# A change to a kernel

A Trainium2 kernel in Tile for eight cores. Each change is traced through the code before it is run; then its result is given, and at the end why.

## The inputs

From the reference program:

~~~python
D_MODEL = 1024
BATCH = 1
SEQ = 512
DEPTH = 1
MIX_WIDTH = D_MODEL
ATT_WIDTH = MIX_WIDTH // 2
ATT_HEAD_DIM = 64
ATT_HEADS = ATT_WIDTH // ATT_HEAD_DIM
ROT_DIM = ATT_HEAD_DIM // 4
ROPE_THETA = 500000.0
MOBA_BLOCK = 256
MOBA_TOPK = 3
Q_CHUNK = 128
MLSTM_WIDTH = MIX_WIDTH - ATT_WIDTH
MLSTM_HEADS = 4
MLSTM_HEAD_DIM = MLSTM_WIDTH // MLSTM_HEADS
MLSTM_CHUNK = 64
CONV_WIDTH = 4
NORM_EPS = 1e-6
IN_SPLITS = (ATT_WIDTH,) * 4 + (MLSTM_WIDTH,) * 5 + (MLSTM_HEADS,) * 2
kernel_name = 'hybrid_moba_mlstm_block'
_drawn_inputs = setup_float32
def setup_float32(seed: int = 0) -> dict:
    key = jax.random.key(0)
    ks = jax.random.split(key, 12)
    f32 = jnp.float32
    nrm = lambda k, shape: jax.random.normal(k, shape, f32)
    in_cols = sum(IN_SPLITS)
    return {
        'x': nrm(ks[0], (BATCH, SEQ, D_MODEL)),
        'pre_norm_g': 1.0 + 0.05 * nrm(ks[1], (DEPTH, D_MODEL)),
        'w_in': nrm(ks[2], (DEPTH, D_MODEL, in_cols)) * D_MODEL ** -0.5,
        'mlstm_i_bias': 0.1 * nrm(ks[3], (DEPTH, MLSTM_HEADS)),
        'mlstm_f_bias': jnp.linspace(3.0, 6.0, MLSTM_HEADS, dtype=f32)[None, :] + 0.01 * nrm(ks[4], (DEPTH, MLSTM_HEADS)),
        'conv_w': nrm(ks[5], (DEPTH, CONV_WIDTH, 2 * MLSTM_WIDTH)) * CONV_WIDTH ** -0.5,
        'conv_b': 0.01 * nrm(ks[6], (DEPTH, 2 * MLSTM_WIDTH)),
        'attn_out_g': 1.0 + 0.05 * nrm(ks[7], (DEPTH, ATT_WIDTH)),
        'mlstm_out_g': 1.0 + 0.05 * nrm(ks[8], (DEPTH, MLSTM_WIDTH)),
        'w_out': nrm(ks[9], (DEPTH, MIX_WIDTH, D_MODEL)) * MIX_WIDTH ** -0.5,
        'post_norm_g': 1.0 + 0.05 * nrm(ks[10], (DEPTH, D_MODEL)),
    }
def setup_float32(seed=0):
    import zlib
    import numpy as np
    out = dict(_drawn_inputs(seed))
    spreads = {}
    factors = {'mlstm_i_bias': 200.0, 'conv_b': 8.0, 'mlstm_out_g': 12.237, 'attn_out_g': 3.435}
    for name, (base, spread) in spreads.items():
        noise = np.random.default_rng([zlib.crc32(name.encode()), seed]).standard_normal(out[name].shape)
        drawn = base * np.exp(spread * noise) if base else spread * noise
        out[name] = jnp.asarray(drawn.astype(out[name].dtype))
    for name, factor in factors.items():
        out[name] = (out[name] * factor).astype(out[name].dtype)
    return out
def setup_inputs():
    return {k: jnp.asarray(v).astype(jnp.bfloat16) for k, v in setup_float32(0).items()}
~~~

## The kernel

This version passes the check below. Parts that the changes do not touch are left out, as marked.

~~~python
import numpy as np
import concourse.bass as bass
from concourse.replica_groups import get_cc_xor_peer_info
from concourse import mybir
F32 = mybir.dt.float32
BF = mybir.dt.bfloat16
A = mybir.AluOpType
AF = mybir.ActivationFunctionType
X = mybir.AxisListType.X
EPS = 1e-6
BIG = 1e30
def input_shard_spec():
    return {}
def _rope_tables():
# ... lines 15 to 18 left out
    cos, sin = np.cos(ang).T, np.sin(ang).T
# ... lines 20 to 35 left out
def _body(tc, ins, outs):
    nc = tc.nc
    x = ins["x"][0]
    w_in = ins["w_in"][0]
    w_out = ins["w_out"][0]
    out = outs[0][0]
    g = nc.gpsimd
    V = nc.vector
    S = nc.scalar
    T = nc.tensor
    from contextlib import ExitStack
    with ExitStack() as es:
        P = es.enter_context(tc.sbuf_pool(name="main", bufs=1))
        PS = es.enter_context(tc.psum_pool(name="psum", bufs=1))
        def sb(shape, dt, name):
            return P.tile(shape, dt, name=name)
        def bank(i, shape, dt=F32):
            return PS.tile(shape, dt, name=f"b{i}")
        xt = sb([128, 4, 1024], BF, "xt")
        xv = x.rearrange("(t p) d -> p t d", p=128)
        wt = sb([128, 8, 642], BF, "wt")
        wv = w_in.rearrange("(k p) c -> p k c", p=128)
        rope = sb([128, 1152], BF, "rope")
        ropeD = nc.inline_tensor(_rope_tables(), name="rope_tab")
        wo = sb([128, 8, 1024], BF, "wo")
        prg = sb([8, 128], BF, "prg")
        prm = sb([12, 128], BF, "prm")
        pbias = sb([128, 2], BF, "pbias")
        pfg = sb([128, 8], F32, "pfg")
        pf = sb([128, 12], F32, "pf")
        gB = sb([128, 512], BF, "gB")
        xres = sb([128, 512], BF, "xres")
        nc.sync.dma_start(out=xt[:, 0, :], in_=xv[:, 0, :])
        nc.sync.dma_start(out=xt[:, 1, :], in_=xv[:, 1, :])
        nc.sync.dma_start(out=prg[:], in_=ins["pre_norm_g"][0].rearrange("(k p) -> k p", p=128))
        for t in range(2, 4):
            nc.sync.dma_start(out=xt[:, t, :], in_=xv[:, t, :])
        warm = sb([128, 512], BF, "warm")
        V.memset(warm[:], 0.0)
        onet = sb([128, 1], F32, "onet")
        epst = sb([128, 1], F32, "epst")
        tmp1 = sb([128, 1], F32, "tmp1")
        V.memset(onet[:], 1.0)
        V.memset(epst[:], EPS)
        S.activation(tmp1[:], onet[:], AF.Sqrt)
        idf = sb([128, 128], F32, "idf")
        idb = sb([128, 128], BF, "idb")
        onesf = sb([128, 128], F32, "onesf")
        g.memset(idf[:], 0.0)
        g.affine_select(out=idf[:], in_=idf[:], compare_op=A.not_equal, fill=1.0, base=0, pattern=[[-1, 128]], channel_multiplier=1)
        V.tensor_copy(idb[:], idf[:])
        g.memset(onesf[:], 1.0)
        pid = nc.partition_id()
        j4 = pid % 4
        base = pid * 128 + (pid // 4) * 1536
        def ldw(gi, pos):
            nc.sync.dma_start(out=wt[:, :, pos * 128 : pos * 128 + 128], in_=wv[:, :, bass.ds(base + 512 * gi, 128)])
        ldw(2, 4)
        with nc.allow_non_contiguous_dma(reason="gate columns"):
            nc.sync.dma_start(out=wt[:, :, 640:641], in_=wv[:, :, bass.ds(4608 + j4, 1)])
            nc.sync.dma_start(out=wt[:, :, 641:642], in_=wv[:, :, bass.ds(4612 + j4, 1)])
        ldw(1, 1)
        ldw(0, 0)
        nc.sync.dma_start(out=rope[:], in_=ropeD[:, :])
        ldw(3, 2)
        nc.sync.dma_start(out=wt[:, :, 384:512], in_=wv[:, :, bass.ds(j4 * 128 + 4096, 128)])
        row = lambda ap, n: ap.rearrange("(o p) -> o p", o=n)
        c4 = bass.ds(j4 * 128, 128)
        cw = ins["conv_w"][0].rearrange("j (w c) -> (j w) c", w=2)
        g.dma_start(out=prm[2:10, :], in_=cw[:, c4])
        g.dma_start(out=prm[10:12, :], in_=row(ins["conv_b"][0], 2)[:, c4])
        with nc.allow_non_contiguous_dma(reason="small params"):
            g.dma_start(out=pbias[:, 0:1], in_=ins["mlstm_i_bias"][0, bass.ds(j4, 1)].partition_broadcast(128))
            g.dma_start(out=pbias[:, 1:2], in_=ins["mlstm_f_bias"][0, bass.ds(j4, 1)].partition_broadcast(128))
        g.dma_start(out=prm[0:1, :], in_=row(ins["attn_out_g"][0, c4], 1))
        g.dma_start(out=prm[1:2, :], in_=row(ins["mlstm_out_g"][0, c4], 1))
        wov = w_out.rearrange("(k p) c -> p k c", p=128)
        for q in range(4):
            nc.sync.dma_start(out=wo[:, 2 * q : 2 * q + 2, :], in_=wov[:, 2 * q : 2 * q + 2, :])
        for h in range(2):
            nc.sync.dma_start(out=gB[64 * h : 64 * h + 64, :], in_=ins["post_norm_g"][0, 512 * h : 512 * h + 512].partition_broadcast(64))
            nc.sync.dma_start(out=xres[64 * h : 64 * h + 64, :], in_=x[bass.ds(pid * 64, 64), 512 * h : 512 * h + 512])
        L = sb([128, 128], F32, "L")
        send = sb([128, 8, 130], BF, "send")
        recv = sb([128, 8, 130], BF, "recv")
        def dummies(wp, n):
            for _ in range(n):
                T.matmul(wp[:], warm[:, 0:128], warm[:], start=True, stop=True)
        hT = sb([128, 8, 512], BF, "hT")
        ssA = sb([128, 4], F32, "ssA")
        ssB = sb([128, 4], F32, "ssB")
        lnv = sb([128, 4], F32, "lnv")
        rstd = sb([128, 4], F32, "rstd")
        dgx = sb([128, 4, 128], BF, "dgx")
        junk = sb([128, 512], BF, "junk")
        junk2 = sb([128, 512], BF, "junk2")
        pgp = bank(4, [128, 8], BF)
        wp7 = bank(5, [128, 512])
        dummies(wp7, 6)
        T.transpose(pgp[:], prg[:], idb[0:8, 0:8])
        def stats(t):
            c = slice(t, t + 1)
            S.activation(junk[:], xt[:, t, 0:512], AF.Square, accum_out=ssA[:, c])
            V.tensor_tensor_reduce(junk2[:], xt[:, t, 512:1024], xt[:, t, 512:1024], 1.0 / 1024, EPS, A.mult, A.add, ssB[:, c])
        def root(t):
            c = slice(t, t + 1)
            S.activation(lnv[:, c], ssA[:, c], AF.Sqrt, scale=1.0 / 1024, bias=ssB[:, c])
        def scale(t):
            c = slice(t, t + 1)
            V.reciprocal(rstd[:, c], lnv[:, c])
            V.tensor_scalar(dgx[:, t, :], idb[:], rstd[:, c], None, A.mult)
        def transp(t, tp):
            for k in range(8):
                T.matmul(tp[k // 2][:, k % 2, (t % 2) * 128 : (t % 2) * 128 + 128], xt[:, t, k * 128 : k * 128 + 128], dgx[:, t, :], start=True, stop=True)
        def evac(hf, tp):
            def one(k, eng):
                o = hT[:, k, 256 * hf : 256 * hf + 256]
                i = tp[k // 2][:, k % 2, :]
                if eng is S:
                    S.activation(o, i, AF.Copy, scale=pfg[:, k : k + 1])
                else:
                    eng.tensor_scalar(o, i, pfg[:, k : k + 1], None, A.mult)
            def pair(q, eng):
                o = hT[:, 2 * q : 2 * q + 2, 256 * hf : 256 * hf + 256]
                eng.tensor_tensor(o, tp[q][:], pfg[:, 2 * q : 2 * q + 2].unsqueeze(2).to_broadcast([128, 2, 256]), A.mult)
            one(0, S)
            pair(1, V)
            one(1, S)
            one(4, S)
            pair(3, V)
            one(5, S)
        def projv(vp, hf, nv):
            for t2 in range(2):
                t = 2 * hf + t2
                for k in range(8):
                    T.matmul(vp[:, t2, 0:nv], hT[:, k, t * 128 : t * 128 + 128], wt[:, k, 512 : 512 + nv], start=k == 0, stop=k == 7)
        tp0 = [bank(q, [128, 2, 256]) for q in range(4)]
        stats(0)
        root(0)
        stats(1)
        scale(0)
        root(1)
        transp(0, tp0)
        dummies(wp7, 2)
        stats(2)
        scale(1)
        root(2)
        transp(1, tp0)
        dummies(wp7, 1)
        V.tensor_copy(pfg[:], pgp[:])
        stats(3)
        scale(2)
        root(3)
        scale(3)
        evac(0, tp0)
        tp1 = [bank(4 + q, [128, 2, 256]) for q in range(4)]
        transp(2, tp1)
        transp(3, tp1)
        evac(1, tp1)
        def params(i):
            pfp = bank(i, [128, 12], BF)
            T.transpose(pfp[:], prm[:], idb[0:12, 0:12])
            V.tensor_copy(pf[:], pfp[:])
        korder = (0, 2, 3, 1, 4, 6, 7, 5)
        def proj_T(ps, c0, lo=0, hi=8):
            for n in range(lo, hi):
                k = korder[n]
                T.matmul(ps, wt[:, k, c0 : c0 + 128], hT[:, k, :], start=n == 0, stop=n == 7)
        def attn_arm():
            with tc.sbuf_pool(name="attn", bufs=1) as ap:
                N = lambda shape, dt, name: ap.tile(shape, dt, name=name)
                msk = N([128, 512], F32, "msk")
# ... lines 208 to 216 stand in the diff
                S.activation(tmp1[:], onet[:], AF.Tanh)
                qb = [N([128, 512], BF, f"qb{w}") for w in range(2)]
# ... lines 219 to 225 stand in the diff
                        T.matmul(vp[:, t, :], hT[:, k, t * 128 : t * 128 + 128], wt[:, k, 512:640], start=k == 0, stop=k == 7)
# ... lines 227 to 238 stand in the diff
                V.tensor_tensor(t1[0][:], qb[0][:], rope[:, 0:512], A.mult)
# ... lines 240 to 253 stand in the diff
                nm, rl = (N([128, 4, 2], F32, n) for n in ("nm", "rl"))
                O = N([128, 4, 128], BF, "O")
                ssq = N([128, 4], F32, "ssq")
# ... lines 257 to 269 stand in the diff
                    S.activation(p[:, 0:w], sm[:, 0:w], AF.Exp, scale=-1.0, bias=nm[:, i, h : h + 1])
                    ps_[n] = p
                def trans(n):
                    i, h = order[n]
                    ptp = bank((3, 6)[n % 2], [128, 4, 128], BF)
                    p = ps_[n]
                    for jb in range(i + 1):
                        T.transpose(ptp[:, jb, :], p[:, jb * 128 : jb * 128 + 128], idb[:])
                    pT = N([128, 4, 128], BF, f"pT{n % 2}")
                    if n in (3, 5):
                        S.activation(pT[:, 0 : i + 1, :], ptp[:, 0 : i + 1, :], AF.Copy)
                    else:
                        V.tensor_copy(pT[:, 0 : i + 1, :], ptp[:, 0 : i + 1, :])
                    pTs[n] = pT
# ... lines 284 to 290 stand in the diff
                    ov = ops[i][:].rearrange("p (h d) -> p h d", h=2)
                    V.reciprocal(rl[:, i, :].unsqueeze(2), ov[:, :, 64:65])
                    V.tensor_tensor(
# ... lines 294 to 344 stand in the diff
                trans(5)
                pv(4)
                transO(2)
                trans(6)
# ... lines 349 to 368 stand in the diff
                U = N([128, 128], F32, "U")
                tri = N([128, 128], F32, "tri")
                zero = N([128, 1], F32, "zero")
                bias2 = N([128, 2], F32, "bias2")
                vS = N([128, 4, 129], BF, "vS")
                onesb = N([128, 512], BF, "onesb")
                ub, dg = {}, {}
                for pos in (1, 0):
                    ub[pos] = N([128, 515], BF, f"ub{pos}")
                    dg[pos] = N([128, 5, 128], BF, f"dg{pos}")
                gh = N([128, 1], F32, "gh")
                g.tensor_copy(bias2[:], pbias[:])
                g.affine_select(out=U[:], in_=onesf[:], compare_op=A.is_ge, fill=0.0, base=0, pattern=[[1, 128]], channel_multiplier=-1)
                g.memset(zero[:], 0.0)
                g.memset(ub[1][:, 0:3], 0.0)
# ... lines 384 to 389 stand in the diff
                    )
                gp = N([128, 2, 4], F32, "gp")
                sp = N([128, 4], F32, "sp")
                vraw = N([128, 4, 128], F32, "vraw")
                vsum = N([128, 4], F32, "vsum")
                nvm = N([128, 4], F32, "nvm")
                S.activation(tmp1[:], onet[:], AF.Softplus)
                vps = [bank(b, [128, 2, 130]) for b in range(2)]
                projv(vps[0], 0, 130)
                params(3)
                taps(1)
                g.memset(tri[:], BIG)
# ... lines 402 to 407 stand in the diff
                        gp[:, :, 2 * b : 2 * b + 2], vps[b][:, :, 128:130].rearrange("p t w -> p w t"), bias2[:].unsqueeze(2).to_broadcast([128, 2, 2]), A.add
                    )
                S.activation(sp[:], gp[:, 1, :], AF.Softplus, scale=-1.0)
                S.activation(tmp1[:], onet[:], AF.Tanh)
                kps = bank(4, [128, 512])
                cum = N([128, 4], F32, "cum")
                V.tensor_tensor_scan(cum[:, 0:3], onesf[:, 0:3], sp[:, 0:3], 0.0, A.mult, A.add)
                for k in range(8):
                    if k == 4:
                        sm = bank(6, [128, 16])
                        T.matmul(sm[:, 0:4], U[:], sp[:], start=True, stop=False)
                        T.matmul(sm[:, 1:4], onesf[:], cum[:, 0:3], start=False, stop=True)
                    proj_T(kps[:], 128, k, k + 1)
                acol, Bc = N([128, 4], F32, "acol"), N([128, 4], F32, "Bc")
                V.tensor_tensor(acol[:], gp[:, 0, :], sm[:, 0:4], A.add)
                V.tensor_copy(Bc[:], sm[:, 0:4])
                for t in range(4):
                    S.activation(vraw[:, t, :], vps[t // 2][:, t % 2, 0:128], AF.Copy, accum_out=vsum[:, t : t + 1])
                g.tensor_scalar(nvm[:], vsum[:], -1.0 / 128, None, A.mult)
                g.tensor_tensor(vS[:, :, 0:128], vraw[:], nvm[:].unsqueeze(2).to_broadcast([128, 4, 128]), A.add)
                S.activation(ub[1][:, 3:515], kps[:], AF.Copy)
                aB = bank(7, [128, 512])
                for t in range(4):
                    T.matmul(aB[:, t * 128 : t * 128 + 128], acol[:, t : t + 1].to_broadcast([128, 128]), idf[:], start=True, stop=True)
                qps = bank(2, [128, 512])
                proj_T(qps[:], 0)
                Mr = N([128, 512], F32, "Mr")
                V.tensor_tensor_scan(Mr[:], aB[:], zero[:, 0:1].to_broadcast([128, 512]), 0.0, A.max, A.max)
                th, r, cps = {}, {}, {}
# ... lines 437 to 449 stand in the diff
                def off(j):
                    S.activation(E[:, j, 128 : 512 - 128 * j], Mr[:, (j + 1) * 128 :], AF.Exp, scale=-1.0, bias=acol[:, j : j + 1])
# ... lines 452 to 515 stand in the diff
                    else:
                        V.tensor_scalar(hm[:, t, :], nps[t][:, 0:128], c[:, t : t + 1], None, A.mult)
                    T.transpose(tps[t // 2][:, (t % 2) * 128 : (t % 2) * 128 + 128], hm[:, t, :], idb[:])
                for b in range(2):
                    V.tensor_tensor(
                        send[:, 4 * b : 4 * b + 4, 0:64],
                        tps[b][:].rearrange("p (d t) -> p d t", d=4),
                        G[:, 256 * b : 256 * b + 256].rearrange("p (d t) -> p d t", d=4),
                        A.mult,
                    )
                dummies(bank(4, [128, 512]), 7)
        with tc.If(pid < 4) as cmp:
            attn_arm()
        with cmp.Else():
            mlstm_arm()
# ... lines 531 to 538 stand in the diff
            cc.wait_inc(rsem, 16, acquire=[recv[:]])
# ... lines 540 to 546 stand in the diff
        def outp(ps, lhs, k0):
            for k in range(k0, k0 + 4):
                for h in range(2):
# ... lines 550 to 556 stand in the diff
        S.activation(ra[:], sr[:], AF.Sqrt, scale=1.0 / 512, bias=epst[:, 0:1])
        V.reciprocal(ra2[:], ra[:])
        S.activation(yms[:], ya[:], AF.Copy, scale=ra2[:, 0:1])
        sy = sb([128, 2], F32, "sy")
        yj = sb([128, 512], F32, "yj")
        sm2 = bank(3, [128, 2])
        for h in range(2):
            sl = slice(256 * h, 256 * h + 256)
            V.tensor_tensor(y[:, sl], ym[:, sl], yms[:, sl], A.add)
            S.activation(yj[:, sl], y[:, sl], AF.Square, accum_out=sy[:, h : h + 1])
            T.matmul(sm2[:, 0:1], L[:], sy[:, h : h + 1], start=h == 0, stop=h == 1)
        V.tensor_tensor(yg[:], y[:], gB[:], A.mult)
        rb, rb2 = sb([128, 1], F32, "rb"), sb([128, 1], F32, "rb2")
        S.activation(rb[:], sm2[:, 0:1], AF.Sqrt, scale=1.0 / 1024, bias=epst[:, 0:1])
        V.reciprocal(rb2[:], rb[:])
        mine = sb([128, 512], BF, "mine")
        V.scalar_tensor_tensor(mine[:], yg[:], rb2[:, 0:1], xres[:], A.mult, A.add)
        every = sb([128, 7, 512], BF, "every")
        total = 0
        with tc.collective(replica_groups=[list(range(8))], shared_outs=[every[:]], sems=1) as cc:
            (rsem,) = cc.sems
            for arm in tc.SwitchCoreId([mybir.EngineType.Pool], n=128):
                rank = arm.logical % 8
                if rank:
                    peer = get_cc_xor_peer_info(arm.logical, rank, node_id_4=arm.node_id_4)
                    cc.remote_dma(
                        every[:, rank - 1, :], mine[:], remote_sem=rsem, pid=peer.peer_pid, routing_id=peer.peer_routing_id, dma_engine_mask=peer.peer_dma_mask
                    )
                else:
                    cc.wait_entry_barrier(synchronizes=[every[:]])
                    total = sum(bin(get_cc_xor_peer_info(arm.logical + r, r, node_id_4=arm.node_id_4).peer_dma_mask).count("1") for r in range(1, 8))
                    cc.wait_inc(rsem, total, acquire=[every[:]])
        ov = out.rearrange("(r t) (h c) -> h t r c", r=8, h=2)
        with tc.If(pid == 0):
            for h in range(2):
                nc.sync.dma_start(out=ov[h][:, 0, :], in_=mine[64 * h : 64 * h + 64, :])
            for h in range(2):
                nc.sync.dma_start(out=ov[h][:, 1:8, :], in_=every[64 * h : 64 * h + 64, :, :])
~~~

## The check

Each version is built for the chip and then run in the instruction-level simulator with its race detector on. The run must end, and the outputs must be finite and agree with the reference within bounds. A version can fail by a data race, a semaphore race, a deadlock, NaN or inf, wrong values, a read of memory that it has not written, or a refusal by the build. The simulator fills memory that was never written with NaN and refuses most reads of bytes that still belong to an earlier tile. Tile gives a tile its slot at its first write; tiles of one tag take their slots in the order in which the code first writes them, while other ready work may be reordered; a deadlock over slots is found when the kernel is built. The race detector takes semaphore waits and drains, with what follows from them, as order. Queue order serves between TensorE's matmuls and transposes, except in the row-tile case below; on another engine it does not order a compute instruction's write after an earlier compute instruction's read, whatever the distance. It also counts as data races, when nothing orders them, two engines on one PSUM bank and 32-partition quadrant, reads included; two matmuls from different row tiles of one tiling mode into one bank and quadrant; and two Pool instructions in which different Q7 cores both read or both write the same 16 partitions, the cores being counted from each operand's start partition. A wait on an engine's compute instruction covers its earlier compute instructions. Most reads of SBUF or PSUM bytes last written under another tensor's name are refused, padding included.

## Change 1, to the kernel above

~~~diff
--- before.py
+++ after.py
@@ -208,9 +208,6 @@
                 g.memset(msk[:], 0.0)
                 g.affine_select(out=msk[:, 384:512], in_=msk[:, 384:512], compare_op=A.is_ge, fill=-BIG, base=0, pattern=[[-1, 128]], channel_multiplier=1)
                 gh = N([128, 1], F32, "gh")
-                qh = [N([128, 512], BF, f"qh{h}") for h in range(2)]
-                for h in range(2):
-                    g.memset(qh[h][64 * (1 - h) : 64 * (1 - h) + 64, :], 0.0)
                 g.memset(send[:, :, 128:130], 0.0)
                 vS = N([128, 4, 2, 65], BF, "vS")
                 g.memset(vS[:, :, :, 64:65], 1.0)
@@ -219,7 +216,8 @@
                 t1 = [N([128, 512], BF, f"t1{w}") for w in range(2)]
                 t2 = [N([128, 512], BF, f"t2{w}") for w in range(2)]
                 kr = N([128, 512], BF, "kr")
-                vp = bank(4, [128, 4, 128])
+                qr = N([128, 512], BF, "qr")
+                vp = bank(0, [128, 4, 128])
                 def vproj(lo, hi):
                     for m in range(lo, hi):
                         t, k = m // 8, m % 8
@@ -227,12 +225,12 @@
                 vproj(0, 16)
                 params(6)
                 g.tensor_scalar(gh[:], pf[:, 0:1], 0.5, None, A.mult)
-                kps = bank(0, [128, 512])
+                kps = bank(1, [128, 512])
                 proj_T(kps[:], 128)
                 S.activation(qb[0][:], kps[:], AF.Copy)
                 qps = bank(2, [128, 512])
                 proj_T(qps[:], 0, 0, 4)
-                rk = bank(1, [128, 512])
+                rk = bank(3, [128, 512])
                 T.matmul(rk[:], rope[:, 1024:1152], qb[0][:], start=True, stop=True)
                 proj_T(qps[:], 0, 4, 8)
                 S.activation(qb[1][:], qps[:], AF.Copy, scale=0.125)
@@ -240,14 +238,12 @@
                 V.tensor_tensor(t2[0][:], rk[:], rope[:, 512:1024], A.mult)
                 V.tensor_tensor(kr[:], t1[0][:], t2[0][:], A.add)
                 vproj(16, 26)
-                rq = bank(3, [128, 512])
+                rq = bank(5, [128, 512])
                 T.matmul(rq[:], rope[:, 1024:1152], qb[1][:], start=True, stop=True)
                 vproj(26, 32)
                 V.tensor_tensor(t1[1][:], qb[1][:], rope[:, 0:512], A.mult)
                 V.tensor_tensor(t2[1][:], rq[:], rope[:, 512:1024], A.mult)
-                for h in range(2):
-                    sl = slice(64 * h, 64 * h + 64)
-                    V.tensor_tensor(qh[h][sl, :], t1[1][sl, :], t2[1][sl, :], A.add)
+                V.tensor_tensor(qr[:], t1[1][:], t2[1][:], A.add)
                 S.activation(vS[:, :, :, 0:64], vp[:].rearrange("p t (h d) -> p t h d", h=2), AF.Copy)
                 thz, thm, azc, mzc = (N([128, 512], F32, n) for n in ("thz", "thm", "azc", "mzc"))
                 gz = N([128, 512], F32, "gz")
@@ -257,13 +253,13 @@
                 oj = N([128, 128], F32, "oj")
                 order = [(i, h) for i in (3, 2, 1, 0) for h in range(2)]
                 ps_, pTs, ops, tps = {}, {}, {}, {}
+                sv = send[:, :, 128:130].bitcast(F32).rearrange("p (t h) f -> p t h f", h=2)
+                g.memset(send[:, :, 128:130].bitcast(F32), 0.0)
                 def score(n):
                     i, h = order[n]
                     w = 128 * (i + 1)
-                    sps = bank(n % 2, [128, 512])
-                    if n >= 5:
-                        dummies(sps, 2)
-                    T.matmul(sps[:, 0:w], qh[h][:, i * 128 : i * 128 + 128], kr[:, 0:w], start=True, stop=True)
+                    sps = bank(1 + n % 2, [128, 512])
+                    T.matmul(sps[:, 0:w], qr[64 * h : 64 * h + 64, i * 128 : i * 128 + 128], kr[64 * h : 64 * h + 64, 0:w], start=True, stop=True)
                     sm = N([128, 512], F32, f"sm{n % 2}")
                     V.tensor_tensor_reduce(sm[:, 0:w], sps[:, 0:w], msk[:, 512 - w : 512], -1.0, 3.0e38, A.add, A.min, nm[:, i, h : h + 1])
                     p = N([128, 512], BF, f"p{n % 3}")
@@ -284,7 +280,7 @@
                 def pv(n):
                     i, h = order[n]
                     if h == 0:
-                        ops[i] = bank((5, 2)[i % 2], [128, 130])
+                        ops[i] = bank((5, 0)[i % 2], [128, 130])
                     for jb in range(i + 1):
                         T.matmul(ops[i][:, 65 * h : 65 * h + 65], pTs[n][:, jb, :], vS[:, jb, h, :], start=jb == 0, stop=jb == i)
                 def scaleO(i):
@@ -294,51 +290,57 @@
                         O[:, i, :].rearrange("p (h d) -> p h d", h=2), ov[:, :, 0:64], rl[:, i, :].unsqueeze(2).to_broadcast([128, 2, 64]), A.mult
                     )
                     S.activation(oj[:], O[:, i, :], AF.Square, accum_out=ssq[:, i : i + 1])
+                    for hh in range(2):
+                        sl = slice(64 * hh, 64 * hh + 64)
+                        S.activation(sv[sl, i, hh, :], ssq[sl, i : i + 1], AF.Copy)
                 def transO(i):
                     if i % 2:
                         tps[i // 2] = bank((4, 7)[i // 2], [128, 256], BF)
                     T.transpose(tps[i // 2][:, (i % 2) * 128 : (i % 2) * 128 + 128], O[:, i, :], idb[:])
-                sv = send[:].rearrange("p (t h) f -> p t h f", h=2)
                 def finish(b):
-                    V.scalar_tensor_tensor(
+                    V.tensor_tensor(
                         send[:, 4 * b : 4 * b + 4, 0:64],
                         tps[b][:].rearrange("p (d t) -> p d t", d=4),
-                        gh[:, 0:1],
                         gz[:, 256 * b : 256 * b + 256].rearrange("p (d t) -> p d t", d=4),
-                        A.mult,
                         A.mult,
                     )
                 azp = bank(7, [128, 512])
-                proj_T(azp[:], 256, 0, 2)
+                mzp = bank(4, [128, 512])
+                one2 = N([128, 1], F32, "one2")
+                g.memset(one2[:], 1.0)
+                th1z, th1m = N([128, 512], F32, "th1z"), N([128, 512], F32, "th1m")
+                mz = lambda lo: proj_T(mzp[:], 384, lo, lo + 2)
+                proj_T(azp[:], 256, 0, 4)
                 score(0)
                 score(1)
-                proj_T(azp[:], 256, 2, 8)
+                proj_T(azp[:], 256, 4, 8)
+                score(2)
                 S.activation(thz[:], azp[:], AF.Tanh, scale=0.5)
+                g.tensor_scalar(th1z[:], thz[:], 1.0, gh[:, 0:1], A.add, A.mult)
+                trans(0)
                 S.activation(azc[:], azp[:], AF.Copy)
-                g.tensor_scalar(thz[:], thz[:], 1.0, None, A.add)
-                g.tensor_tensor(gz[:], thz[:], azc[:], A.mult)
-                score(2)
-                trans(0)
-                mzp = bank(4, [128, 512])
-                proj_T(mzp[:], 384, 0, 4)
+                g.tensor_tensor(gz[:], th1z[:], azc[:], A.mult)
+                mz(0)
                 score(3)
                 trans(1)
                 pv(0)
-                proj_T(mzp[:], 384, 4, 8)
+                mz(2)
                 score(4)
-                S.activation(thm[:], mzp[:], AF.Tanh, scale=0.5)
-                S.activation(mzc[:], mzp[:], AF.Copy)
-                g.tensor_scalar(thm[:], thm[:], 1.0, None, A.add)
-                g.tensor_tensor(send[:, :, 64:128], thm[:].rearrange("p (d t) -> p d t", d=8), mzc[:].rearrange("p (d t) -> p d t", d=8), A.mult)
                 trans(2)
                 pv(1)
                 scaleO(3)
+                mz(4)
                 score(5)
                 trans(3)
                 pv(2)
+                mz(6)
+                S.activation(thm[:], mzp[:], AF.Tanh, scale=0.5)
+                g.tensor_scalar(th1m[:], thm[:], 1.0, one2[:, 0:1], A.add, A.mult)
+                score(6)
                 transO(3)
-                score(6)
                 trans(4)
+                S.activation(mzc[:], mzp[:], AF.Copy)
+                g.tensor_tensor(send[:, :, 64:128], th1m[:].rearrange("p (d t) -> p d t", d=8), mzc[:].rearrange("p (d t) -> p d t", d=8), A.mult)
                 pv(3)
                 scaleO(2)
                 score(7)
@@ -349,20 +351,14 @@
                 pv(5)
                 scaleO(1)
                 trans(7)
+                finish(1)
                 pv(6)
                 transO(1)
-                finish(1)
                 pv(7)
                 scaleO(0)
                 transO(0)
-                for h in range(2):
-                    sl = slice(64 * h, 64 * h + 64)
-                    V.tensor_copy(sv[sl, :, h, 128:129], ssq[sl, :].unsqueeze(2))
-                for h in range(2):
-                    sl = slice(64 * h, 64 * h + 64)
-                    V.tensor_tensor(sv[sl, :, h, 129:130], ssq[sl, :].unsqueeze(2), sv[sl, :, h, 128:129], A.subtract)
                 finish(0)
-                dummies(bank(0, [128, 512]), 4)
+                dummies(bank(2, [128, 512]), 6)
         def mlstm_arm():
             with tc.sbuf_pool(name="ml", bufs=1) as ap:
                 N = lambda shape, dt, name: ap.tile(shape, dt, name=name)
@@ -384,6 +380,9 @@
                 g.memset(ub[0][:, 0:3], 0.0)
                 g.memset(onesb[:], 1.0)
                 g.memset(vS[:, :, 128:129], 1.0)
+                g.memset(send[:, :, 64:130], 0.0)
+                mh = N([128, 1], F32, "mh")
+                g.memset(mh[:], -0.5)
                 def taps(pos):
                     g.tensor_tensor(
                         dg[pos][:], idf[:].unsqueeze(1).to_broadcast([128, 5, 128]), pf[:, 2 + pos : 12 : 2].unsqueeze(2).to_broadcast([128, 5, 128]), A.mult
@@ -402,6 +401,9 @@
                 g.affine_select(out=tri[:], in_=tri[:], compare_op=A.is_gt, fill=0.0, base=0, pattern=[[-1, 128]], channel_multiplier=1)
                 taps(0)
                 g.tensor_scalar(gh[:], pf[:, 1:2], 0.25, None, A.mult)
+                hb, one2 = N([128, 1], F32, "hb"), N([128, 1], F32, "one2")
+                g.tensor_scalar(hb[:], pf[:, 11:12], 0.5, None, A.mult)
+                g.memset(one2[:], 1.0)
                 projv(vps[1], 1, 130)
                 for b in range(2):
                     V.tensor_tensor(
@@ -437,13 +439,11 @@
                 for pos in (1, 0):
                     th[pos] = N([128, 512], F32, f"th{pos}")
                     r[pos] = N([128, 512], BF, f"r{pos}")
-                def conv(pos):
-                    cps[pos] = bank(3 + 2 * pos, [128, 512])
-                    T.matmul(cps[pos][:], dg[pos][:, 4, :], onesb[:], start=True, stop=False)
+                def conv(ps, pos, lo, hi):
+                    if pos == 0:
+                        T.matmul(ps, dg[pos][:, 4, :], onesb[:, lo:hi], start=True, stop=False)
                     for jj in range(4):
-                        T.matmul(cps[pos][:], dg[pos][:, jj, :], ub[pos][:, jj : jj + 512], start=False, stop=jj == 3)
-                def silu(pos):
-                    V.scalar_tensor_tensor(r[pos][:], th[pos][:], 1.0, cps[pos][:], A.add, A.mult)
+                        T.matmul(ps, dg[pos][:, jj, :], ub[pos][:, jj + lo : jj + hi], start=pos == 1 and jj == 0, stop=jj == 3)
                 MD = N([128, 4, 128], F32, "MD")
                 E = N([128, 4, 640], F32, "E")
                 mt, em = N([128, 4], F32, "mt"), N([128, 4], F32, "em")
@@ -452,64 +452,83 @@
                 off(0)
                 for j in range(4):
                     V.scalar_tensor_tensor(MD[:, j, :], Mr[:, j * 128 : j * 128 + 128], acol[:, j : j + 1], tri[:], A.subtract, A.add)
-                conv(1)
+                cps1 = bank(5, [128, 512])
+                conv(cps1[:], 1, 0, 512)
                 S.activation(ub[0][:, 3:515], qps[:], AF.Copy)
                 S.activation(E[:, :, 0:128], MD[:], AF.Exp, scale=-1.0)
-                conv(0)
+                cq = [bank(3, [128, 256]), bank(0, [128, 256])]
+                for b in range(2):
+                    conv(cq[b][:], 0, 256 * b, 256 * b + 256)
+                S.activation(th[1][:], cps1[:], AF.Tanh, scale=0.5, bias=hb[:, 0:1])
+                thk = N([128, 512], F32, "thk")
+                g.tensor_scalar(thk[:], th[1][:], 1.0, one2[:, 0:1], A.add, A.mult)
                 off(1)
-                S.activation(th[1][:], cps[1][:], AF.Tanh, scale=0.5)
+                for b in range(2):
+                    sl = slice(256 * b, 256 * b + 256)
+                    S.activation(th[0][:, sl], cq[b][:], AF.Tanh, scale=0.5)
+                V.scalar_tensor_tensor(r[1][:], cps1[:], pf[:, 11:12], thk[:], A.add, A.mult)
+                for b in range(2):
+                    sl = slice(256 * b, 256 * b + 256)
+                    V.scalar_tensor_tensor(r[0][:, sl], th[0][:, sl], 1.0, cq[b][:], A.add, A.mult)
                 off(2)
-                silu(1)
-                S.activation(th[0][:], cps[0][:], AF.Tanh, scale=0.5)
-                silu(0)
+                sm2 = bank(6, [128, 16])
+                for t in range(4):
+                    T.matmul(sm2[:, t : t + 1], Mr[0:1, t * 128 : t * 128 + 128], onesf[0:1, 0:1], start=True, stop=True)
                 ogp = bank(4, [128, 512])
-                proj_T(ogp[:], 256, 0, 5)
+                proj_T(ogp[:], 256, 0, 2)
                 tho, G = N([128, 512], F32, "tho"), N([128, 512], F32, "G")
                 kS, qS = r[1], r[0]
                 wS = []
                 sbk = [bank(b, [128, 512]) for b in (5, 2, 7, 3)]
+                def sc(j, lo, hi):
+                    lo = max(lo, 128 * j)
+                    T.matmul(sbk[j][:, lo - 128 * j : hi - 128 * j], kS[:, j * 128 : j * 128 + 128], qS[:, lo:hi], start=True, stop=True)
+                sc(0, 0, 256)
+                sc(1, 0, 256)
                 for j in range(4):
-                    n = 512 - 128 * j
-                    sps = sbk[j][:, 0:n]
-                    T.matmul(sps, kS[:, j * 128 : j * 128 + 128], qS[:, j * 128 : 512], start=True, stop=True)
-                    w = N([128, n], BF, f"w{j}")
-                    V.scalar_tensor_tensor(w[:], sps, 0.25 * 128 ** -0.5, E[:, j, 0:n], A.mult, A.mult)
-                    wS.append(w)
-                sm2 = bank(6, [128, 16])
-                for t in range(4):
-                    T.matmul(sm2[:, t : t + 1], Mr[0:1, t * 128 : t * 128 + 128], onesf[0:1, 0:1], start=True, stop=True)
+                    sc(j, 256, 512)
                 V.tensor_tensor(mt[:], Bc[:], sm2[:, 0:4], A.subtract)
                 S.activation(em[:], mt[:], AF.Exp, scale=2.0)
                 g.tensor_scalar(em[:], em[:], 1.0e36, EPS, A.min, A.mult)
-                proj_T(ogp[:], 256, 5, 8)
-                S.activation(tho[:], ogp[:], AF.Tanh, scale=0.5)
-                g.tensor_scalar(G[:], tho[:], 1.0, gh[:, 0:1], A.add, A.mult)
-                mh = N([128, 1], F32, "mh")
-                g.memset(mh[:], -0.5)
-                g.memset(send[:, :, 64:130], 0.0)
+                for j in range(4):
+                    n = 512 - 128 * j
+                    w = N([128, n], BF, f"w{j}")
+                    V.scalar_tensor_tensor(w[:], sbk[j][:, 0:n], 0.25 * 128 ** -0.5, E[:, j, 0:n], A.mult, A.mult)
+                    wS.append(w)
                 nps = [bank(b, [128, 130]) for b in (0, 1, 6, 5)]
-                for t in range(4):
-                    for j in range(t + 1):
-                        T.matmul(nps[t][:, 0:129], wS[j][:, (t - j) * 128 : (t - j) * 128 + 128], vS[:, j, :], start=j == 0, stop=j == t)
-                wp0 = bank(3, [128, 512])
-                dummies(wp0, 6)
                 nq, d2, vr, c = (N([128, 4], F32, n) for n in ("nq", "d2", "vr", "c"))
                 nj = N([128, 128], F32, "nj")
                 st = N([128, 2, 6], F32, "st")
                 mv = N([128, 4, 2], F32, "mv")
-                for t in (0, 2):
+                proj_T(ogp[:], 256, 2, 4)
+                def num(t):
+                    for j in range(t + 1):
+                        T.matmul(nps[t][:, 0:129], wS[j][:, (t - j) * 128 : (t - j) * 128 + 128], vS[:, j, :], start=j == 0, stop=j == t)
+                def stat(t):
                     S.activation(nq[:, t : t + 1], nps[t][:, 128:129], AF.Copy)
                     S.activation(nj[:], nps[t][:, 0:128], AF.Square, scale=128.0 ** -0.5, accum_out=mv[:, t, 1:2])
-                for b, t in enumerate((1, 3)):
-                    V.bn_stats(st[:, b, :], nps[t][:, 0:128])
-                    V.tensor_copy(nq[:, t : t + 1], nps[t][:, 128:129])
-                    V.bn_aggr(mv[:, t, :], st[:, b, :])
-                V.tensor_tensor(d2[:], nq[:], nq[:], A.mult)
-                V.scalar_tensor_tensor(d2[:], d2[:], EPS, em[:], A.mult, A.max)
+                num(0)
+                stat(0)
+                proj_T(ogp[:], 256, 4, 6)
+                num(1)
+                stat(1)
+                proj_T(ogp[:], 256, 6, 8)
+                num(2)
+                S.activation(tho[:], ogp[:], AF.Tanh, scale=0.5)
+                g.tensor_scalar(G[:], tho[:], 1.0, gh[:, 0:1], A.add, A.mult)
+                stat(2)
+                num(3)
+                wp0 = bank(2, [128, 512])
+                dummies(wp0, 5)
+                V.tensor_copy(nq[:, 3:4], nps[3][:, 128:129])
+                V.bn_stats(st[:, 0, :], nps[3][:, 0:128])
+                V.scalar_tensor_tensor(d2[:], nq[:], EPS, nq[:], A.mult, A.mult)
+                V.bn_aggr(mv[:, 3, :], st[:, 0, :])
+                V.tensor_tensor(d2[:], d2[:], em[:], A.max)
                 V.tensor_tensor(vr[:], mv[:, :, 1], d2[:], A.add)
                 g.tensor_tensor(c[:], vr[:], mh[:].to_broadcast([128, 4]), A.pow)
                 hm = N([128, 4, 128], BF, "hm")
-                tps = [bank(b, [128, 256], BF) for b in (2, 7)]
+                tps = [bank(b, [128, 256], BF) for b in (3, 7)]
                 for t in range(4):
                     if t % 2 == 0:
                         S.activation(hm[:, t, :], nps[t][:, 0:128], AF.Copy, scale=c[:, t : t + 1])
@@ -531,8 +550,6 @@
         g.memset(L[:], 0.0)
         for d in (-64, 0, 64):
             g.affine_select(out=L[:], in_=L[:], compare_op=A.not_equal, fill=1.0, base=d, pattern=[[-1, 128]], channel_multiplier=1)
-        Lb = sb([128, 128], BF, "Lb")
-        g.tensor_copy(Lb[:], L[:])
         with tc.collective(replica_groups=[list(range(8))], shared_outs=[recv[:]], sems=1) as cc:
             (rsem,) = cc.sems
             cc.remote_dma_broadcast_einops(recv[:], send[:], remote_sem=rsem, rearrange="R p S f -> S p R f")
@@ -540,7 +557,7 @@
         S.activation(tmp1[:], onet[:], AF.Sqrt)
         ya = bank(0, [128, 512])
         ym = bank(1, [128, 512])
-        sm = bank(2, [128, 8])
+        sm = bank(2, [128, 4])
         sr = sb([128, 1], F32, "sr")
         ra, ra2 = sb([128, 1], F32, "ra"), sb([128, 1], F32, "ra2")
         yms, y, yg = sb([128, 512], F32, "yms"), sb([128, 512], F32, "y"), sb([128, 512], F32, "yg")
@@ -550,7 +567,7 @@
                     T.matmul(ps[64 * h : 64 * h + 64, :], lhs[:, k - k0, :], wo[:, k, 512 * h : 512 * h + 512], start=k == k0, stop=k == k0 + 3)
         hg = sb([128, 4, 64], BF, "hg")
         V.tensor_tensor(hg[:], recv[:, 4:8, 0:64], recv[:, 0:4, 64:128], A.mult)
-        T.matmul(sm[:].rearrange("p (k f) -> p k f", k=4), Lb[:], recv[:, 0:4, 128:130], start=True, stop=True)
+        T.matmul(sm[:].unsqueeze(2), L[:], recv[:, 0:4, 128:130].bitcast(F32), start=True, stop=True)
         outp(ya, recv[:, 0:4, 0:64], 0)
         V.reduce_sum(sr[:], sm[:], axis=X)
         outp(ym, hg, 4)
~~~

### Trace

1. Hunks in diff order.
 - Attention: `qh` and its zero memsets go; `qr` [128,512] BF is added. `vp` moves to bank 0, `kps` to 1, `rk` to 3, `rq` to 5.
 - `score`: `sps` in bank `1 + n % 2`, contraction over 64 partitions. `sv` becomes an F32 bitcast of `send[:, :, 128:130]`, with a second memset.
 - `pv` in banks (5, 0). `scaleO` writes `sv` from ScalarE. `finish` drops `gh`; `th1z`, `th1m`, `one2` are new; `mzp` is projected in pairs; the hi/lo split goes; the tail dummies use bank 2.
 - mLSTM: early memsets of `send` and `mh`; `hb` and `one2`; `conv` rewritten with `cps1` (bank 5) and `cq` (banks 3, 0); `sm2` moved; `sc` splits the scores; `num`/`stat` interleave with `ogp`; `wp0` in bank 2; `tps` in banks 3, 7.
 - Tail: `Lb` goes; `sm` is [128,4]; the matmul takes `L` and an F32 view of `recv`.

2. Do the score matmuls put different row tiles into one bank? `order` gives h = n % 2. Trip 0 uses partitions 0–63 into bank 1, trip 1 partitions 64–127 into bank 2, trip 4 is h=0 in bank 1, trip 7 is h=1 in bank 2. Bank 1 sees only row tile 0 and bank 2 only row tile 64. `kps`, `qps` and the last dummies use all rows, and are separate tiles of those tags with the VectorE or ScalarE reads between. The Trainium skill warns that different row tiles may not share a bank at once; `bank(1 + n % 2, ...)` keeps them apart.

3. Is the K=64 product the same? Both operands start at `64 * h`, so they lie in the same row group, legal at 0 or 64. Formerly the other half of `qh[h]` was zero; now it is not contracted. `V.tensor_tensor(qr[:], t1[1][:], t2[1][:], A.add)` writes all 128 partitions first. Values agree.

4. Attention banks by tag.
 - b0: `tp0[0]`, `vp`, `ops[3]`, `ops[1]`. `ops[3]` is first written in pv(0), after the ScalarE copy to `vS` ends `vp`. `ops[1]` starts in pv(4), after scaleO(3).
 - b5: `wp7`, `tp1[1]`, `rq`, `ops[2]`, `ops[0]`; pv(6) follows scaleO(2).
 - b3: `tp0[3]`, `rk`, even `ptp`. b6: `tp1[2]`, `pfp`, odd `ptp`.
 - b7: `azp`, then `tps[1]` at transO(3); both `azp` reads (`thz`, `azc`) precede it.
 - b4: `mzp`, then `tps[0]` at transO(1); `thm` and `mzc` precede it.
 No tile's release depends on a later user of its own tag, so no slot cycle appears.

5. Accumulation groups left open: `mz(0)`, `mz(2)`, `mz(4)`, `mz(6)` cover n = 0..7 with start at 0 and stop at 7, alone in bank 4. `azp` runs 0–4 then 4–8, alone in bank 7. In `vp` each t finishes its eight k before t+1 starts, so a start clears only finished groups' bits, not data.

6. Gates: `th1z = (tanh + 1) * gh`, `gz = th1z * azc`, and `finish` multiplies by `gz`, so the factor moved and was not lost. `gh` follows `params(6)`. `th1m` uses `one2` = 1.0, memset earlier on Pool. The operands of `g.tensor_scalar` are SBUF, legal for GpSimd. finish(1) now follows transO(3) and transO(2), both writers of `tps[1]`.

7. The F32 view of `send`: the row is 130 BF = 260 bytes, the slice begins at byte 256, and 256 + 260·d is a multiple of 4 for d = 0..7. `sv[sl, i, hh, :]` is d = 2i + hh on partitions 64·hh onward, the index the old copies used. For i=3, hh=1: d=7, partitions 64–127. The other half is zero from the memset. Both memsets run on Pool with the same partitions per core, and dependencies on the tile order ScalarE's writes behind them. Does anything read those bytes as BF numbers? The low half of an F32 can spell a BF NaN pattern. Only the remote copy moves them under the BF type, and a copy preserves bytes; the arithmetic read is `recv[:, 0:4, 128:130].bitcast(F32)`. Whether the simulator judges copied patterns is not printed, so this remains a small risk.

8. Tail matmul: `L` F32 has ones at offsets −64, 0, 64, so each output row sums both halves, one of them zero. Output `sm[:].unsqueeze(2)` is [128,4,1], matching the moving shape. `reduce_sum` adds four heads-pairs where it formerly added eight hi/lo parts: same sum.

9. Conv. For pos 1 the bias matmul is absent and jj=0 starts the group; the bias returns as `hb = 0.5 * pf[:, 11:12]` inside tanh and as `cps1 + pf[:, 11:12]`. Index 11 equals the last of `2 + pos : 12 : 2`. `params(3)` is traced before `hb`. For pos 0, each `cq[b]` starts with `dg[0][:, 4]` and adds four taps at `jj + lo : jj + hi`; for b=1, jj=3 that is 259:515, inside 515 columns. `r[0]` and `r[1]` equal the former SiLU forms.

10. `sc` by hand: sc(0,0,256) fills 0:256 and sc(0,256,512) the rest. sc(1,0,256) fills 0:128, sc(1,256,512) fills 128:384. j=2 fills 0:256, j=3 fills 0:128. These are exactly the `n` columns the `w{j}` reads take. Each uses start on disjoint columns, with no open sum to lose.

11. mLSTM banks: b0 `vps[0]`, `cq[1]`, `nps[0]`; b3 `pfp`, `cq[0]`, `sbk[3]`, `tps[0]`; b5 `cps1`, `sbk[0]`, `nps[3]`; b6 `sm`, `sm2`, `nps[2]`; b2 `qps`, `sbk[1]`, `wp0`; b7 `aB`, `sbk[2]`, `tps[1]`. Each earlier tile's last read is traced before the next first write. `ogp` keeps bank 4 alone through ranges 0–2, 2–4, 4–6, 6–8.

12. Statistics: stat(0..2) write `nq` columns 0–2 and `mv[:, t, 1]`; column 3 comes from `tensor_copy` and `bn_aggr`. `d2 = nq·EPS·nq`, then max with `em`, is the former formula. Every column read by `vr` is written. `mh` and `send[:, :, 64:130]` are written once, earlier.

13. Weighing: no certain fault was met. The riskiest new access is the F32 view of `send`, carried by the BF copy; `recv[:, 0:4, 128:130].bitcast(F32)` closes it in value. The 64-row score tiles come next, closed by the bank parity. The forecast is that the version passes.

Verdict before the run: it passes the check (chance of passing: 75 in 100).

### Result

The version produced NaN or inf.

~~~text
concourse.bass_interp.WorkerFailure: Worker process crashed during simulation: 1 (exit code 1), 3 (exit code 1), 4 (exit code 1)
Worker 1 raised bass_rust.NonfiniteError: send_165 has 1 nan elements, 0.006009615384615385%
(The other workers' errors are in this exception's `raised`, and on stderr.)
~~~

## Trying a fix

Step 7's risk is the fault: 0.00601% is 1 of 16640 = 128 × 130, one BF slice of `send`, where the F32 low half of an `ssq` value likely spells NaN. The messages of workers 3 and 4 are cut. The sums must travel as finite BF hi and lo.

~~~diff
--- before.py
+++ after.py
@@ -254,6 +254,5 @@
                 order = [(i, h) for i in (3, 2, 1, 0) for h in range(2)]
                 ps_, pTs, ops, tps = {}, {}, {}, {}
-                sv = send[:, :, 128:130].bitcast(F32).rearrange("p (t h) f -> p t h f", h=2)
-                g.memset(send[:, :, 128:130].bitcast(F32), 0.0)
+                sv = send[:].rearrange("p (t h) f -> p t h f", h=2)
                 def score(n):
                     i, h = order[n]
@@ -293,5 +292,6 @@
                     for hh in range(2):
                         sl = slice(64 * hh, 64 * hh + 64)
-                        S.activation(sv[sl, i, hh, :], ssq[sl, i : i + 1], AF.Copy)
+                        S.activation(sv[sl, i, hh, 128:129], ssq[sl, i : i + 1], AF.Copy)
+                        V.tensor_tensor(sv[sl, i, hh, 129:130], ssq[sl, i : i + 1], sv[sl, i, hh, 128:129], A.subtract)
                 def transO(i):
                     if i % 2:
@@ -551,4 +551,6 @@
         for d in (-64, 0, 64):
             g.affine_select(out=L[:], in_=L[:], compare_op=A.not_equal, fill=1.0, base=d, pattern=[[-1, 128]], channel_multiplier=1)
+        Lb = sb([128, 128], BF, "Lb")
+        g.tensor_copy(Lb[:], L[:])
         with tc.collective(replica_groups=[list(range(8))], shared_outs=[recv[:]], sems=1) as cc:
             (rsem,) = cc.sems
@@ -558,5 +560,5 @@
         ya = bank(0, [128, 512])
         ym = bank(1, [128, 512])
-        sm = bank(2, [128, 4])
+        sm = bank(2, [128, 8])
         sr = sb([128, 1], F32, "sr")
         ra, ra2 = sb([128, 1], F32, "ra"), sb([128, 1], F32, "ra2")
@@ -568,5 +570,5 @@
         hg = sb([128, 4, 64], BF, "hg")
         V.tensor_tensor(hg[:], recv[:, 4:8, 0:64], recv[:, 0:4, 64:128], A.mult)
-        T.matmul(sm[:].unsqueeze(2), L[:], recv[:, 0:4, 128:130].bitcast(F32), start=True, stop=True)
+        T.matmul(sm[:].rearrange("p (k f) -> p k f", k=4), Lb[:], recv[:, 0:4, 128:130], start=True, stop=True)
         outp(ya, recv[:, 0:4, 0:64], 0)
         V.reduce_sum(sr[:], sm[:], axis=X)
~~~

Both columns now hold numbers rounded to BF, finite whenever `ssq` is, and the tail sums four hi/lo pairs through `Lb` as the passing version did. The per-tile writes in `scaleO` stay. The new VectorE subtract reads a ScalarE result, a dependency that Tile orders. The main risk is a second fault, since worker 4 also stopped and its message is cut. Chance of passing: 82 in 100.

The patched version passed the check.

The pass confirms that BF numbers in columns 128:130 end the failure and that no second fault stops the check; the patched version was not run on a chip. The patch cures the fault that the check reports, bit patterns that no arithmetic reads as BF. Why worker 4 stopped is not shown, since its message is cut. The patch gives up the F32 tail matmul and the removal of `Lb`, and adds a VectorE subtract per half. "must travel as finite BF hi and lo" is too strong: a separate F32 tile sent under its own type would also avoid the BF view. Dropping the second memset was not tested alone.

## Why change 1 failed

The check's text names only "NaN or inf". The message shows the rule that decides: a NaN in an intermediate tile fails, judged under the type of the read, here the BF copy of `send`. Before the change the columns held a rounded sum and its remainder, two real BF numbers.

On a chip only the checker objects: the Trainium skill's page on DMA has plain copies moving bytes, and the arithmetic reads them back as F32.

The trace in hindsight. Step 7 reached the cause and dropped it as "a small risk", because the rule for copied patterns is not printed. The check's text requires finite outputs and also lists NaN or inf as a failure of its own, without limiting it to the outputs, so a copy under the BF type was a place to expect the test.

The step also made no count. A BF pattern is NaN when its eight exponent bits are all ones and its fraction is nonzero: 2 × 127 of 65536, about 1 in 258 if the bits are random. Each of the four attention cores stores 512 floats, so about eight NaN patterns are expected over the run. The risk was large once copies are judged.

Step 13 then said the F32 read of `recv` "closes it in value". That read comes after the copy and settles only the final arithmetic, not what the copy shows the checker.

Steps 4 and 11 do not list every tile of every bank, `vps[1]` and `nps[1]` in bank 1 for example. The patched version keeps those banks and passed, so no fault was hidden there from the check.

To carry over. When a change packs F32 values into a BF tile through a bitcast, find each later read under the BF type, copies between cores included, and count how many low halves can spell NaN or inf. A later bitcast back protects the values, not a finiteness check on the copy.
